# A change to a kernel

A Trainium2 kernel in Tile for eight cores. Each change is traced through the code before it is run; then its result is given, and at the end why.

## The inputs

From the reference program:

~~~python
D_MODEL = 1024
BATCH = 1
SEQ = 512
DEPTH = 1
CHUNK = 64
HEAD_DIM = 64
HA_Q = 8
HA_KV = 2
HA_GROUP = HA_Q // HA_KV
WINDOW = 128
WIN_CHUNKS = WINDOW // CHUNK
HB = 8
B_PAST_CHUNKS = 8
B_BAND = (B_PAST_CHUNKS + 1) * CHUNK
REL_CLIP = 256
T5_BUCKETS = 32
T5_MAX_DIST = 128
N_GROUPS = 4
EXPERTS_PER_GROUP = 8
EXPERT_FF = 256
TOP_K = 2
EPS = 1e-6
NEG = -1e30
N_BRANCH = 2
A_Q = HA_Q * HEAD_DIM
A_KV = HA_KV * HEAD_DIM
B_W = HB * HEAD_DIM
IN_COLS = A_Q + 2 * A_KV + 3 * B_W
SPLITS = (A_Q, A_Q + A_KV, A_Q + 2 * A_KV, A_Q + 2 * A_KV + B_W, A_Q + 2 * A_KV + 2 * B_W)
kernel_name = "hybrid_chunk_causal_swa_sink_relpos_hier_moe"
_drawn_inputs = setup_float32
def setup_float32(seed: int = 0) -> dict:
    key = jax.random.key(0)
    ks = jax.random.split(key, 24)
    f32 = jnp.float32
    nrm = lambda k, shape, scale: jax.random.normal(k, shape, f32) * scale
    L, D = DEPTH, D_MODEL
    return {
        "x": nrm(ks[0], (BATCH, SEQ, D), 1.0),
        "t5_table": nrm(ks[1], (T5_BUCKETS, HA_Q), 0.5),
        "mix_norm_g": 1.0 + nrm(ks[2], (L, D), 0.05),
        "w_in": nrm(ks[3], (L, D, IN_COLS), D ** -0.5),
        "attn_sinks": nrm(ks[4], (L, HA_Q), 0.5),
        "relpos_table": nrm(ks[5], (L, 2 * REL_CLIP + 1, HB), 0.5),
        "w_branch_a": nrm(ks[6], (L, A_Q, D), A_Q ** -0.5),
        "w_branch_b": nrm(ks[7], (L, B_W, D), B_W ** -0.5),
        "w_gate": nrm(ks[8], (L, D, N_BRANCH * D), D ** -0.5),
        "b_gate": nrm(ks[9], (L, N_BRANCH * D), 0.1),
        "w_out": nrm(ks[10], (L, D, D), D ** -0.5),
        "ffn_norm_g": 1.0 + nrm(ks[11], (L, D), 0.05),
        "w_router_group": nrm(ks[12], (L, D, N_GROUPS), D ** -0.5),
        "b_router_group": nrm(ks[13], (L, N_GROUPS), 0.01),
        "w_router_expert": nrm(ks[14], (L, D, N_GROUPS * EXPERTS_PER_GROUP), D ** -0.5),
        "b_router_expert": nrm(ks[15], (L, N_GROUPS * EXPERTS_PER_GROUP), 0.01),
        "w_expert_gate": nrm(ks[16], (L, N_GROUPS, EXPERTS_PER_GROUP, D, EXPERT_FF), D ** -0.5),
        "w_expert_up": nrm(ks[17], (L, N_GROUPS, EXPERTS_PER_GROUP, D, EXPERT_FF), D ** -0.5),
        "w_expert_down": nrm(ks[18], (L, N_GROUPS, EXPERTS_PER_GROUP, EXPERT_FF, D), EXPERT_FF ** -0.5),
        "final_norm_g": 1.0 + nrm(ks[19], (D,), 0.05),
    }
def setup_float32(seed=0):
    import zlib
    import numpy as np
    out = dict(_drawn_inputs(seed))
    spreads = {}
    factors = {'attn_sinks': 8.0, 'b_gate': 2.931, 'b_router_group': 10.859, 'b_router_expert': 3.198}
    for name, (base, spread) in spreads.items():
        noise = np.random.default_rng([zlib.crc32(name.encode()), seed]).standard_normal(out[name].shape)
        drawn = base * np.exp(spread * noise) if base else spread * noise
        out[name] = __import__('jax').numpy.asarray(drawn.astype(out[name].dtype))
    for name, factor in factors.items():
        out[name] = (out[name] * factor).astype(out[name].dtype)
    return out
def setup_inputs():
    return {k: jnp.asarray(v).astype(jnp.bfloat16) for k, v in setup_float32(0).items()}
~~~

## The kernel

This version passes the check below. Parts that the changes do not touch are left out, as marked.

~~~python
import numpy as np
import ml_dtypes
from concourse import bass, mybir
from concourse.libnrt import PhysicalAddress, logical_to_physical_core_id
from concourse.replica_groups import get_dma_mask_from_physical
BF = mybir.dt.bfloat16
F32 = mybir.dt.float32
I32 = mybir.dt.int32
G = [list(range(8))]
A8 = ("core_a", "core_b", "hbm")
ACT = mybir.ActivationFunctionType
ALU = mybir.AluOpType
AX = mybir.AxisListType
NEG = -1e30
EPS = 1e-6
CAP = 64
BIG = 2.0 ** 60
def input_shard_spec():
    return {
        "t5_table": (None, A8),
        "attn_sinks": (None, A8),
        "relpos_table": (None, None, A8),
        "w_gate": (None, None, A8),
        "b_gate": (None, A8),
    }
def t5_bucket(rel):
    n, ret = abs(rel), 16 if rel > 0 else 0
    return ret + (n if n < 8 else 8 + sum(n >= e for e in (12, 16, 23, 32, 46, 64, 91)))
def host_consts():
    hot = np.zeros((32, 384))
    for j in range(384):
        hot[t5_bucket(127 - j), j] = 1.0
    ident = np.eye(128)
    return [a.astype(ml_dtypes.bfloat16) for a in (np.concatenate([ident, ident[::-1]], axis=1), hot)]
def kernel(tc, ins, outs):
# ... lines 36 to 38 left out
    E = mybir.EngineType
    Sync, NoSync = mybir.DependencyClass.Sync, mybir.DependencyClass.NoSync
    with tc.sbuf_pool(name="sb", bufs=1) as pool, tc.psum_pool(name="ps", bufs=1) as pp:
        def sb(name, shape, dt=BF, tag=None, bufs=1):
            return pool.tile(list(shape), dt, name=name, tag=tag or name, bufs=bufs)
        def bank(name="m"):
            return pp.tile([128, 512], F32, name="m_" + name, tag="m", bufs=5)
        def obank(name):
            return pp.tile([128, 512], F32, name="o_" + name, tag="o", bufs=1)
        def tbank(name="t"):
            return pp.tile([128, 1024], BF, name="t_" + name, tag="t", bufs=2)
        def after(d, trig, why, cls=Sync):
            tc.add_manual_dep(d.ins, trig.ins.name, mybir.DependencyInfo(cls, mybir.DependencyReason.DATA), reason=why)
        gAll, oAll = [sb("gAll%d" % i, [128, 8, 64]) for i in range(2)], sb("oAll", [128, 8, 64])
        Hall = [sb("Hall%d" % i, [128, 8, n]) for i, n in enumerate((128, 384))]
        mall, wall, fall = sb("mall", [64, 8, 4]), sb("wall", [64, 8, 4]), sb("fall", [64, 8, 1])
        recv = [sb("recv%d" % i, [128, 8, 256]) for i in range(2)]
        OG = [sb("OG%d" % i, [128, 8, 256]) for i in range(2)]
        shared = [gAll[0][:], oAll[:], Hall[0][:], mall[:], wall[:], Hall[1][:]] + [r[:] for r in recv] + [o[:] for o in OG] + [fall[:], gAll[1][:]]
        with tc.manual_schedule(engines={E.SP, E.PE, E.Activation, E.DVE, E.Pool}), \
# ... lines 59 to 61 left out
            def send(i, dst, src, **kw):
                inc[i] = cc.remote_dma_broadcast_einops(dst, src, remote_sem=sem[i], **kw)
                return cc.last_trigger
            def receive(i):
                cc.wait_inc(sem[i], inc[i], acquire=[shared[i]])
            def exchange(i, dst, src, **kw):
                t = send(i, dst, src, **kw)
                receive(i)
                return t
# ... lines 71 to 87 left out
            ident, flip = cI[:, 0:128], cI[:, 128:256]
            nc.sync.dma_start(out=xs[:, 1, :], in_=xv[:, 1, :])
            nc.sync.dma_start(out=xs[:, 2, :], in_=xv[:, 2, :])
            nc.sync.dma_start(out=xs[:, 3, :], in_=xv[:, 3, :])
            pid = nc.sync.partition_id()
            wq = sb("wq", [128, 8, 6, 64])
            w_in = ins["w_in"][0].rearrange("(k p) n -> p k n", p=128)
            r64 = pid * 64
            g64 = (pid // 4) * 64
            offs = (r64, r64 + 768, g64 + 512, r64 + 1280, g64 + 640, r64 + 1792)
            def wqload(i):
                nc.sync.dma_start(out=wq[:, :, i, :], in_=w_in[:, :, bass.ds(offs[i], 64)])
            for i in (2, 3, 0, 1):
                wqload(i)
            wg = sb("wg", [128, 8, 256])
            nc.gpsimd.dma_start(out=ext[513:768].unsqueeze(1), in_=tab[0, 512:513, :].broadcast_to([255, 1]))
            sinkr, row0 = sb("sinkr", [128, 1]), sb("row0", [128, 128])
            nc.gpsimd.memset(sinkr[:], 0.0)
            nc.gpsimd.dma_start(out=sinkr[0:1, :], in_=ins["attn_sinks"][:, :])
            nc.gpsimd.dma_start(out=smr2[8:10, :], in_=ins["b_gate"][0].rearrange("(k p) -> k p", p=128))
            nc.gpsimd.dma_start(out=smr2[0:8, :], in_=ins["ffn_norm_g"][0].rearrange("(k p) -> k p", p=128))
            identF, pair0 = sb("identF", [128, 128], F32), sb("pair", [128, 2, 64], F32)
            nc.gpsimd.tensor_copy(identF[:], ident)
# ... lines 111 to 115 left out
            nc.vector.memset(warm[:], 0.0)
            def heat(n):
                wps = obank("warm")
                for _ in range(n):
                    nc.tensor.matmul(wps[:], lhsT=warm[:, 0:128], rhs=warm[:], start=True, stop=True)
# ... lines 121 to 123 left out
            gT = sb("gT", [128, 18], F32)
            def square(t):
                nc.scalar.activation(junk[:], xs[:, t, :], ACT.Square, scale=1.0 / 32, accum_out=ss[:, t:t + 1])
            def rstd(t):
                c = slice(t, t + 2)
                nc.gpsimd.tensor_scalar(rr[:, c], ss[:, c], EPS, None, op0=ALU.add)
                nc.gpsimd.tensor_tensor(rr[:, c], rr[:, c], mhalf[:].broadcast_to([128, 2]), op=ALU.pow)
            heat(5)
            gap = gT[:, 0:8].unsqueeze(2).broadcast_to([128, 8, 128])
            tps = {}
            def norm_a(t):
                na = 0 if t else 2
                tb = pp.tile([128, 1024], BF, name="xb", tag="m", bufs=5)
                ta = pp.tile([128, 1024], BF, name="xa", tag="m", bufs=5) if na else None
                tps[t] = (ta, tb, na)
                for k in range(8):
                    o = ta[:, k * 128:(k + 1) * 128] if k < na else tb[:, (k - na) * 128:(k - na + 1) * 128]
                    nc.tensor.transpose(o, xs[:, t, k * 128:(k + 1) * 128], ident)
            def norm_b(t):
                cols = slice(t * 128, t * 128 + 128)
                ta, tb, na = tps[t]
                for k in range(na):
                    nc.scalar.activation(hT[:, k, cols], ta[:, k * 128:(k + 1) * 128], ACT.Copy, scale=gT[:, k:k + 1])
                nc.vector.tensor_tensor(hT[:, na:, cols], tb[:, 0:(8 - na) * 128].rearrange("p (k n) -> p k n", n=128), gap[:, na:, :], op=ALU.mult)
            smp = tbank("sm")
            nc.tensor.transpose(smp[:, 0:8], smr[:], ident[0:8, 0:8])
            nc.vector.tensor_copy(gT[:, 0:8], smp[:, 0:8])
            norm_a(0)
            square(0)
            norm_b(0)
            norm_a(1)
            square(1)
            rstd(0)
            norm_b(1)
            norm_a(2)
            square(2)
            vps = bank("va")
            nc.tensor.matmul(vps[0:1, 0:384], lhsT=t5[:], rhs=hot[:], start=True, stop=True)
            va = sb("va", [1, 384])
            nc.scalar.activation(va[:], vps[0:1, 0:384], ACT.Copy)
            vext = tc.dram_tile([384], BF, name="vext")
            nc.gpsimd.dma_start(out=vext[:].unsqueeze(0), in_=va[:])
            norm_b(2)
            norm_a(3)
            square(3)
            norm_b(3)
            rstd(2)
            TB, TA = sb("TB", [128, 512]), sb("TA", [128, 256])
            eap, vap = ext[:], vext[:]
            nc.sync.dma_start(out=TB[:], in_=bass.AP(tensor=eap.tensor, offset=eap.offset + 129, ap=[[1, 128], [1, 512]]))
            wqload(4)
            wqload(5)
            nc.sync.dma_start(out=TA[:], in_=bass.AP(tensor=vap.tensor, offset=vap.offset, ap=[[1, 128], [1, 256]]))
            nc.sync.dma_start(out=wg[:], in_=ins["w_gate"][0].rearrange("(k p) n -> p k n", p=128))
            hbg = sb("hbg", [128, 2], F32)
            nc.gpsimd.memset(TB[0:64, 0:64], NEG)
            nc.gpsimd.memset(TA[0:64, 0:64], NEG)
            nc.gpsimd.memset(TA[64:128, 128:256], NEG)
            nc.gpsimd.memset(TA[0:64, 192:256], NEG)
            nc.gpsimd.tensor_tensor(pair0[:, 0], ident[:, 0:64], ident[:, 64:128], op=ALU.add)
            nc.gpsimd.tensor_scalar(pair0[:, 1], pair0[:, 0], 1.0 / 1024, None, op0=ALU.mult)
            nc.gpsimd.tensor_copy(pair0[:, 0], pair0[:, 1])
            quad = sb("quad", [128, 4, 32], F32)
            for q in range(4):
                nc.gpsimd.tensor_tensor(quad[:, q], pair0[:, 0, 0:32], pair0[:, 0, 32:64], op=ALU.add)
            quad = quad[:].rearrange("p a b -> p (a b)")
# ... lines 190 to 193 left out
            for i in range(2):
                nc.gpsimd.affine_select(out=tri[:, i, :], in_=ones[:, 0:64], pattern=[[1, 64]], compare_op=ALU.is_ge, fill=0.0,
                                        base=0, channel_multiplier=-1)
                nc.gpsimd.tensor_scalar(dup[:, i, :], ident[0:64, 0:64], 1024.0, None, op0=ALU.mult)
            nc.gpsimd.iota(iota[:], pattern=[[1, 64], [0, 4]], base=1, channel_multiplier=0, allow_small_or_imprecise_dtypes=True)
            tri, dup, ones = tri[:].rearrange("p a b -> p (a b)"), dup[:].rearrange("p a b -> p (a b)"), ones[:]
            wab = sb("wab", [128, 8, 1024])
            d = nc.sync.dma_start(out=wab[0:64], in_=ins["w_branch_a"][0].rearrange("(r p) n -> p r n", p=64))
            nc.sync.dma_start(out=wab[64:128], in_=ins["w_branch_b"][0].rearrange("(r p) n -> p r n", p=64))
            wo = sb("wo", [128, 8, 1024])
            wov = ins["w_out"][0].rearrange("(k p) n -> p k n", p=128)
            xres, gg = sb("xres", [128, 512]), sb("gg", [128, 256])
            wre, wrg, rb = sb("wre", [128, 8, 32]), sb("wrg", [128, 8, 4]), sb("rb", [64, 36])
            for h in range(2):
                hs = slice(h * 64, h * 64 + 64)
                c = slice(h * 512, h * 512 + 512)
                nc.sync.dma_start(out=xres[hs, :], in_=x[0, bass.ds(pid * 64, 64), c])
            nc.sync.dma_start(out=wrg[:], in_=ins["w_router_group"][0].rearrange("(p k) n -> p k n", k=8))
            nc.sync.dma_start(out=wre[:], in_=ins["w_router_expert"][0].rearrange("(p k) n -> p k n", k=8))
            nc.sync.dma_start(out=rb[:, 0:4], in_=ins["b_router_group"][:, :].broadcast_to([64, 4]))
            nc.sync.dma_start(out=rb[:, 4:36], in_=ins["b_router_expert"][:, :].broadcast_to([64, 32]))
            nc.sync.dma_start(out=wo[:, 0:4], in_=wov[:, 0:4])
            nc.sync.dma_start(out=wo[:, 4:6], in_=wov[:, 4:6])
            wge, wue, wde = sb("wge", [128, 8, 4, 256]), sb("wue", [128, 8, 4, 256]), sb("wde", [128, 2, 4, 1024])
            def wload(name, e):
                dst = {"w_expert_gate": wge, "w_expert_up": wue, "w_expert_down": wde}[name]
                src = ins[name][0].rearrange("g e (k p) n -> (g e) p k n", p=128)
                return nc.sync.dma_start(out=dst[:, :, e, :], in_=src[bass.ds(pid * 4 + e, 1)].squeeze(0))
            wr = sb("wr", [128, 8, 36])
            nc.gpsimd.tensor_scalar(wr[:, :, 0:4], wrg[:], BIG, None, op0=ALU.mult)
            nc.gpsimd.tensor_scalar(rb[:, 0:4], rb[:, 0:4], BIG, None, op0=ALU.mult)
            nc.gpsimd.tensor_copy(wr[:, :, 4:36], wre[:])
            Rs = sb("Rs", [128, 512], F32)
            def spread(t0):
                p = bank("R")
                c = slice(t0 * 128, t0 * 128 + 256)
                for t in range(t0, t0 + 2):
                    nc.tensor.matmul(p[:, (t - t0) * 128:(t - t0) * 128 + 128], lhsT=rr[:, t:t + 1].broadcast_to([128, 128]), rhs=identF[:],
                                     start=True, stop=True)
                nc.scalar.activation(Rs[:, c], p[:, 0:256], ACT.Copy)
            def small_t():
                p = tbank("sm2")
                nc.tensor.transpose(p[:, 0:10], smr2[:], ident[0:10, 0:10])
                nc.vector.tensor_copy(gT[:, 8:18], p[:, 0:10])
                nc.gpsimd.tensor_scalar(hbg[:], gT[:, 16:18], 0.5, None, op0=ALU.mult)
            qT, kT, vv = sb("qT", [128, 512]), sb("kT", [128, 512]), sb("vv", [128, 4, 128])
            pk = {}
            def kproj(t):
                if t % 2 == 0:
                    pk[t] = bank("k")
                o = pk[t - t % 2][:, (t % 2) * 128:(t % 2) * 128 + 128]
                for k in range(8):
                    nc.tensor.matmul(o, lhsT=wq[:, k, 2:4, :], rhs=hT[:, k, t * 128:t * 128 + 128], start=k == 0, stop=k == 7)
            def kout(t):
                c = slice(t * 128, t * 128 + 256)
                nc.vector.tensor_tensor(kT[:, c], pk[t][:, 0:256], Rs[:, c], op=ALU.mult)
            def qproj(t0, n):
                p = bank("q")
                cols = slice(t0 * 128, (t0 + n) * 128)
                for k in range(8):
                    nc.tensor.matmul(p[:, 0:n * 128], lhsT=wq[:, k, 0:2, :], rhs=hT[:, k, cols], start=k == 0, stop=k == 7)
                nc.vector.scalar_tensor_tensor(qT[:, cols], p[:, 0:n * 128], 0.125, Rs[:, cols], op0=ALU.mult, op1=ALU.mult)
            def vproj(t0, n):
                p = pp.tile([128, 512], F32, name="v", tag="t", bufs=2)
                for t in range(t0, t0 + n):
                    o = p[:, (t - t0) * 128:(t - t0 + 1) * 128]
                    for k in range(8):
                        nc.tensor.matmul(o, lhsT=hT[:, k, t * 128:t * 128 + 128], rhs=wq[:, k, 4:6, :], start=k == 0, stop=k == 7)
                for t in range(t0, t0 + n):
                    nc.vector.tensor_scalar(vv[:, t, :], p[:, (t - t0) * 128:(t - t0 + 1) * 128], rr[:, t:t + 1], None, op0=ALU.mult)
# ... lines 264 to 280 left out
            def rowmax(t):
                sA, sB, na, nb, t0 = st[t]
                nc.vector.tensor_reduce(nm[:, t, 0:1], sA[:, 0:na + 1], axis=AX.X, op=ALU.max, negate=True)
                nc.vector.tensor_reduce(nm[:, t, 1:2], sB[:, 0:nb], axis=AX.X, op=ALU.max, negate=True)
            def expo(t):
                sA, sB, na, nb, t0 = st[t]
                PA = pool.tile([128, 258], BF, name="PA", tag="PA", bufs=4)
                PB = pool.tile([128, 512], BF, name="PB", tag="PB", bufs=4)
                nc.scalar.activation(PA[:, 0:na + 1], sA[:, 0:na + 1], ACT.Exp, bias=nm[:, t, 0:1], accum_out=den[:, t, 0:1])
                nc.scalar.activation(PB[:, 0:nb], sB[:, 0:nb], ACT.Exp, bias=nm[:, t, 1:2], accum_out=den[:, t, 1:2])
                st[t] = st[t] + (PA, PB)
            def probs_t(t):
                sA, sB, na, nb, t0, PA, PB = st[t]
                n = (na + nb) // 128
                tp = tbank("P")
                for j in range(n):
                    src = PA[:, j * 128:(j + 1) * 128] if j * 128 < na else PB[:, j * 128 - na:(j + 1) * 128 - na]
                    nc.tensor.transpose(tp[:, j * 128:(j + 1) * 128], src, ident)
                PT = pool.tile([128, 768], BF, name="PT", tag="PT", bufs=3)
                nc.vector.tensor_copy(PT[:, 0:n * 128], tp[:, 0:n * 128])
                nc.vector.reciprocal(rec[:, t, :], den[:, t, :])
                st[t] = st[t] + (PT,)
            Ob = {}
            def pv(t):
                sA, sB, na, nb, t0, PA, PB, PT = st[t]
                if not Ob:
                    Ob[0] = obank("O")
                O = Ob[0][:, t * 128:t * 128 + 128]
                for j in range(na // 128):
                    nc.tensor.matmul(O[:, 0:64], lhsT=PT[:, j * 128:(j + 1) * 128], rhs=vv[:, t0 + j, 0:64],
                                     start=j == 0, stop=j == na // 128 - 1)
                for j in range(t + 1):
                    nc.tensor.matmul(O[:, 64:128], lhsT=PT[:, na + j * 128:na + (j + 1) * 128], rhs=vv[:, j, 64:128],
                                     start=j == 0, stop=j == t)
                osb = pool.tile([128, 128], BF, name="osb", tag="osb", bufs=4)
                nc.vector.tensor_tensor(osb[:].rearrange("p (a d) -> p a d", a=2), O.rearrange("p (a d) -> p a d", a=2),
                                        rec[:, t, :].unsqueeze(2).broadcast_to([128, 2, 64]), op=ALU.mult)
                st[t] = st[t] + (osb,)
            def o_t(ts):
                tp = tbank("o")
                for t in ts:
                    nc.tensor.transpose(tp[:, t * 128:t * 128 + 128], st[t][-1][:], ident)
                cols = slice(min(ts) * 128, max(ts) * 128 + 128)
                return nc.scalar.activation(oT[:, cols], tp[:, cols], ACT.Copy)
            gate = sb("gate", [128, 2, 512])
            gps = {}
            def gmm(b, ks, lo=0, hi=512):
                if (b, lo) not in gps:
                    gps[b, lo] = bank("g")
                for k in ks:
                    nc.tensor.matmul(gps[b, lo][:, lo:hi], lhsT=wg[:, k, b * 128:(b + 1) * 128], rhs=hT[:, k, lo:hi], start=k == 0, stop=k == 7)
            def gact(b, parts):
                gt = pool.tile([128, 512], BF, name="gt", tag="gt", bufs=2)
                gr = pool.tile([128, 512], F32, name="gr", tag="gr", bufs=1)
                for lo, hi in parts:
                    c = slice(lo, hi)
                    nc.vector.tensor_tensor(gr[:, c], gps[b, lo][:, c], Rs[:, c], op=ALU.mult)
                    nc.scalar.activation(gt[:, c], gr[:, c], ACT.Tanh, bias=hbg[:, b:b + 1], scale=0.5)
                for lo, hi in parts:
                    c = slice(lo, hi)
                    last = nc.vector.tensor_scalar(gate[:, b, c], gt[:, c], 0.5, 0.5, op0=ALU.mult, op1=ALU.add)
                return last
# ... lines 343 to 356 left out
            expo(3)
            expo(2)
            vproj(2, 2)
            scores(1)
            scores(0)
            rowmax(1)
            rowmax(0)
            probs_t(3)
            expo(1)
            vproj(0, 2)
            probs_t(2)
            expo(0)
            pv(3)
            gmm(0, range(0, 1))
            probs_t(1)
            pv(2)
            gmm(0, range(1, 2))
            probs_t(0)
            pv(1)
            gmm(0, range(2, 3))
            pv(0)
            o_t([3, 2, 1])
            gmm(0, range(3, 4))
            last_o = o_t([0])
            small_t()
            gmm(0, range(4, 8))
            gact_first = gact(0, [(0, 512)])
            gmm(1, range(0, 8), 0, 256)
            gmm(1, range(0, 8), 256, 512)
            exchange(1, oAll[:], oT[:].rearrange("p (S f) -> p S f", S=8), rearrange="R p S f -> S p R f")
            exchange(0, gAll[0][:], gate[:, 0].rearrange("p (S f) -> p S f", S=8), rearrange="R p S f -> S p R f")
            gact_last = gact(1, [(0, 256), (256, 512)])
            exchange(11, gAll[1][:], gate[:, 1].rearrange("p (S f) -> p S f", S=8), rearrange="R p S f -> S p R f")
            d = nc.sync.dma_start(out=wo[:, 6:8], in_=wov[:, 6:8])
            after(d, last_o, "with E1")
            d = wload("w_expert_gate", 0)
            after(d, gact_first, "with E0")
            d = wload("w_expert_up", 0)
            after(d, gact_last, "with the second E0")
            wload("w_expert_gate", 1)
            wload("w_expert_up", 1)
            wload("w_expert_gate", 2)
            WT, wrf = sb("WT", [36, 128, 8]), sb("wrf", [128, 8, 36], F32)
            def router_rows():
                wtp = tbank("wt")
                for k in range(8):
                    nc.tensor.transpose(wtp[0:36, k * 128:(k + 1) * 128], wr[:, k, :], ident)
                nc.scalar.activation(WT[:].rearrange("n p k -> n k p"), wtp[0:36, :].rearrange("n (k p) -> n k p", k=8), ACT.Copy)
            def router_weights():
                wtf = WT[:].rearrange("n p k -> n (p k)")
                wtq = tbank("wq")
                for k in range(8):
                    nc.tensor.transpose(wtq[:, k * 36:(k + 1) * 36], wtf[:, k * 128:(k + 1) * 128], ident[0:36, 0:36])
                nc.vector.tensor_tensor(wrf[:], wtq[:, 0:288].rearrange("p (k n) -> p k n", k=8),
                                        gT[:, 8:16].unsqueeze(2).broadcast_to([128, 8, 36]), op=ALU.mult)
            heat(1)
            ys = sb("ys", [128, 2, 512])
            mA, mB, mg = sb("mA", [128, 512]), sb("mB", [128, 512]), sb("mg", [128, 512])
            for q in range(2):
                ya, yb = bank("ya"), bank("yb")
                for i in range(4):
                    nbk = 2 * i + q
                    for r in range(8):
                        for lo, y in ((0, ya), (64, yb)):
                            nc.tensor.matmul(y[:, i * 64:(i + 1) * 64], lhsT=wab[lo:lo + 64, r, nbk * 128:(nbk + 1) * 128],
                                             rhs=oAll[lo:lo + 64, r, :], start=r == 0, stop=r == 7)
                c = slice(q * 256, q * 256 + 256)
                nc.scalar.activation(ys[:, 0, c], ya[:, 0:256], ACT.Copy)
                nc.scalar.activation(ys[:, 1, c], yb[:, 0:256], ACT.Copy)
            router_rows()
            for q in range(2):
                c = slice(q * 256, q * 256 + 256)
                gq = gAll[q][:].rearrange("p a f -> p (a f)")
                nc.vector.tensor_tensor(mA[:, c], ys[:, 0, c], gq[:, 0:256], op=ALU.mult)
# ... lines 431 to 433 left out
            for k in range(8):
                if k == 5:
                    router_weights()
                for h in range(2):
                    nc.tensor.matmul(xp[h * 64:h * 64 + 64, :], lhsT=mg[:, k * 64:(k + 1) * 64], rhs=wo[:, (k % 4) * 2 + k // 4, h * 512:(h + 1) * 512],
                                     start=k == 0, stop=k == 7)
            heat(2)
            x2 = sb("x2", [128, 512], F32)
            for q in range(2):
                c = slice(q * 256, q * 256 + 256)
                nc.vector.tensor_tensor(x2[:, c], xp[:, c], xres[:, c], op=ALU.add)
            for i in range(2):
# ... lines 446 to 449 left out
            for q in range(2):
                c = slice(q * 256, q * 256 + 256)
                xt_ps = bank("x2T")
                for j in range(2):
                    nc.tensor.transpose(xt_ps[:, j * 128:(j + 1) * 128], x2[:, (q * 2 + j) * 128:(q * 2 + j + 1) * 128], identF)
                nc.scalar.activation(junk[:, c], x2[:, c], ACT.Square, accum_out=sq[:, q:q + 1])
                nc.vector.tensor_copy(x2T[:, q * 2:q * 2 + 2, :].rearrange("p a f -> p (a f)"), xt_ps[:, 0:256])
            lgp, r2p = bank("lg"), bank("r2")
            r2, ms2 = sb("r2", [128, 1], F32), sb("ms2", [128, 1], F32)
            def lgmm(j, first, last):
                for h in range(2):
                    nc.tensor.matmul(lgp[0:64, 0:36], lhsT=x2T[:, j, h * 64:h * 64 + 64], rhs=wrf[:, h * 4 + j, :],
                                     start=first and h == 0, stop=last and h == 1)
# ... lines 463 to 469 left out
            hb = sb("hb", [128, 512])
            nc.scalar.activation(hb[:, 0:128], x2[:, 0:128], ACT.Copy, scale=r2[:])
            exchange(2, Hall[0][:], hb[:, 0:128], repeat="R p f -> S p R f")
            nc.scalar.activation(hb[:, 128:512], x2[:, 128:512], ACT.Copy, scale=r2[:])
            H = slice(0, 64)
            lg = sb("lg", [64, 36], F32)
            nc.vector.scalar_tensor_tensor(lg[:], lgp[H, 0:36], r2[H], rb[:], op0=ALU.mult, op1=ALU.add)
            ngm = sb("ngm", [64, 2], F32)
            nc.vector.tensor_reduce(ngm[:, 0:1], lg[:, 0:4], axis=AX.X, op=ALU.max, negate=True)
            em = sb("em", [64, 32], F32)
            nc.vector.scalar_tensor_tensor(em[:].rearrange("p (g e) -> p g e", g=4), lg[:, 0:4].unsqueeze(2).broadcast_to([64, 4, 8]),
                                           ngm[:, 0:1], lg[:, 4:36].rearrange("p (g e) -> p g e", g=4), op0=ALU.add, op1=ALU.add)
            v8 = sb("v8", [64, 8], F32)
            nc.vector.max(v8[:], em[:])
            mmine, wmine = sb("mmine", [64, 32]), sb("wmine", [64, 32])
            mm = nc.vector.tensor_scalar(mmine[:], em[:], v8[:, 1:2], None, op0=ALU.is_ge)
            exchange(3, mall[:], mmine[:].rearrange("p (S e) -> p S e", S=8), rearrange="R p S e -> S p R e")
            exchange(5, Hall[1][:], hb[:, 128:512], repeat="R p f -> S p R f")
            d = wload("w_expert_up", 2)
            after(d, mm, "with E3")
            for q in range(4):
                nc.sync.dma_start(out=gg[q * 32:q * 32 + 32, :],
                                  in_=ins["final_norm_g"][q * 256:q * 256 + 256].unsqueeze(0).broadcast_to([32, 256]))
            nv1 = sb("nv1", [64, 1], F32)
            nc.vector.tensor_scalar(nv1[:], v8[:, 0:1], -1.0, None, op0=ALU.mult)
            ge, zg = sb("ge", [64, 4], F32), sb("zg", [64, 1], F32)
            nc.vector.tensor_scalar(ngm[:, 1:2], ngm[:, 0:1], 1.0 / BIG, None, op0=ALU.mult)
            nc.scalar.activation(ge[:], lg[:, 0:4], ACT.Exp, bias=ngm[:, 1:2], scale=1.0 / BIG, accum_out=zg[:])
            ex = sb("ex", [64, 32], F32)
            nc.scalar.activation(ex[:], em[:], ACT.Exp, bias=nv1[:])
            heat(9)
            pos = bank("pos")
            mf = mall[:].rearrange("p r e -> p (r e)")
            nc.tensor.matmul(pos[:, 0:32], lhsT=tri, rhs=mf, start=True, stop=False)
            nc.tensor.matmul(pos[:, 0:32], lhsT=dup, rhs=mf, start=False, stop=False)
            for r in range(7):
                nc.tensor.matmul(pos[:, (r + 1) * 4:32].rearrange("p (r e) -> p r e", e=4), lhsT=ones,
                                 rhs=mall[:, r:r + 1, :].broadcast_to([64, 7 - r, 4]), start=False, stop=r == 6)
            pb = sb("pb", [128, 8, 4])
            nc.vector.tensor_scalar(pb[:].rearrange("p r e -> p (r e)"), pos[:, 0:32], -1024.0, None, op0=ALU.add)
            Sel = sb("Sel", [128, 8, 64, 4])
            io = iota[:].unsqueeze(1).broadcast_to([128, 2, 64, 4])
            for q in range(4):
                nc.vector.tensor_tensor(Sel[:, 2 * q:2 * q + 2], io, pb[:, 2 * q:2 * q + 2, :].unsqueeze(2).broadcast_to([128, 2, 64, 4]),
                                        op=ALU.is_equal)
            wx, s2 = sb("wx", [64, 32], F32), sb("s2", [64, 1], F32)
            nc.vector.scalar_tensor_tensor(wx[:], em[:], v8[:, 1:2], ex[:], op0=ALU.is_ge, op1=ALU.mult, accum_out=s2[:])
            zz = sb("zz", [64, 1], F32)
            nc.vector.tensor_tensor(zz[:], s2[:], zg[:], op=ALU.mult)
            nc.vector.reciprocal(zz[:], zz[:])
            wm = nc.vector.tensor_scalar(wmine[:], wx[:], zz[:], 0.5, op0=ALU.mult, op1=ALU.mult)
            exchange(4, wall[:], wmine[:].rearrange("p (S e) -> p S e", S=8), rearrange="R p S e -> S p R e")
            for i, (n, e) in enumerate([("w_expert_gate", 3), ("w_expert_up", 3)] + [("w_expert_down", e) for e in range(4)]):
                d = wload(n, e)
                if i == 0:
                    after(d, wm, "with E4")
            XT = sb("XT", [128, 8, 4, 64], tag="big0")
            SelW = sb("SelW", [64, 8, 64, 4])
            for j in range(4):
                xb = [bank("x0"), bank("x1")]
                for r in range(8):
                    for h in range(2):
                        nc.tensor.matmul(xb[h][:, 0:256], lhsT=Hall[min(j, 1)][h * 64:h * 64 + 64, r, max(j - 1, 0) * 128:max(j - 1, 0) * 128 + 128],
                                         rhs=Sel[h * 64:h * 64 + 64, r, :, :].rearrange("p c e -> p e c"), start=r == 0, stop=r == 7)
                for h in range(2):
                    k = h * 4 + j
                    dst = XT[:, k, :, :].rearrange("p e c -> p (e c)")
                    if h:
                        nc.vector.tensor_scalar(dst, xb[h][:, 0:256], gT[:, 8 + k:9 + k], None, op0=ALU.mult)
                    else:
                        nc.scalar.activation(dst, xb[h][:, 0:256], ACT.Copy, scale=gT[:, 8 + k:9 + k])
            ovf, om = sb("ovf", [64, 1]), sb("om", [64, 1], F32)
            nc.vector.tensor_reduce(om[:], pb[0:64].rearrange("p r e -> p (r e)"), axis=AX.X, op=ALU.max)
            nc.vector.tensor_scalar(ovf[:], om[:], CAP + 0.5, None, op0=ALU.is_ge)
            exchange(10, fall[:], ovf[:], repeat="R p f -> S p R f")
            SelT = sb("SelT", [128, 2, 8, 64])
            for q in range(4):
                q2 = slice(2 * q, 2 * q + 2)
                nc.vector.tensor_tensor(SelW[:, q2], Sel[0:64, q2], wall[:, q2, :].unsqueeze(2).broadcast_to([64, 2, 64, 4]), op=ALU.mult)
            def sel_t():
                tpS = tbank("S")
                for pr in range(2):
                    for r in range(8):
                        c0 = (pr * 8 + r) * 64
                        for e2 in range(2):
                            nc.tensor.transpose(tpS[e2 * 64:e2 * 64 + 64, c0:c0 + 64], SelW[:, r, :, pr * 2 + e2], ident[0:64, 0:64])
                nc.scalar.activation(SelT[:].rearrange("p a r f -> p (a r f)"), tpS[:], ACT.Copy)
            hsl = sb("hsl", [128, 4, 2, 64])
            for e in range(4):
                pgu = bank("gu")
                for i, w in enumerate((wge, wue)):
                    for f in range(2):
                        o = pgu[:, (i * 2 + f) * 64:(i * 2 + f + 1) * 64]
                        for k in range(8):
                            nc.tensor.matmul(o, lhsT=w[:, k, e, f * 128:(f + 1) * 128], rhs=XT[:, k, e, :], start=k == 0, stop=k == 7)
                if e == 2:
                    sel_t()
                th = pool.tile([128, 128], F32, name="th", tag="th", bufs=2)
                nc.scalar.activation(th[:], pgu[:, 0:128], ACT.Tanh, scale=0.5)
                sg = pool.tile([128, 128], F32, name="sg", tag="sg", bufs=2)
                nc.vector.scalar_tensor_tensor(sg[:], th[:], 1.0, pgu[:, 0:128], op0=ALU.add, op1=ALU.mult)
                nc.vector.tensor_tensor(hsl[:, e].rearrange("p f c -> p (f c)"), sg[:], pgu[:, 128:256], op=ALU.mult)
            Y = sb("Y", [128, 2, 2, 512], tag="big2")
            def down(pr, pc):
                yp = bank("y") if pr else pp.tile([128, 512], F32, name="y", tag="t", bufs=2)
                for f in range(2):
                    for e2 in range(2):
                        e = pr * 2 + e2
                        nc.tensor.matmul(yp[e2 * 64:e2 * 64 + 64, :], lhsT=hsl[:, e, f, :],
# ... lines 579 to 584 left out
                else:
                    nc.scalar.activation(dst, ypv, ACT.Copy)
            part = sb("part", [128, 2, 8, 256], tag="big1")
            def comb(cp, u, s, pr):
                for i in range(2):
                    for c4 in range(4):
                        nc.tensor.matmul(cp[c4 * 32:c4 * 32 + 32, i * 256:i * 256 + 256], lhsT=SelT[:, pr, s + i, u * 32:u * 32 + 32],
                                         rhs=Y[:, pr, c4 // 2, (c4 % 2) * 256:(c4 % 2) * 256 + 256], start=pr == 0 and i == 0,
                                         stop=pr == 1 and i == 1, tile_position=(0, c4 * 32))
# ... lines 594 to 603 left out
            nc.vector.tensor_copy(flag[:], fmax[0:1])
            nc.vector.tensor_scalar(keep[:], fmax[:], 0.5, None, op0=ALU.is_lt)
            for u in range(2):
                for i in range(4):
# ... lines 608 to 610 left out
                    comb(cp, u, 2 * i, 1)
                    dst = part[:, u, 2 * i:2 * i + 2, :].rearrange("p s f -> p (s f)")
                    if i % 2:
                        nc.scalar.activation(dst, cp[:], ACT.Copy, scale=keep[:])
                    else:
                        nc.vector.tensor_scalar(dst, cp[:], keep[:], None, op0=ALU.mult)
                send(6 + u, recv[u][:], part[:, u], rearrange="R p S f -> S p R f")
            fv = nc.values_load(flag[0:1, 0:1], min_val=0, max_val=64)
            with tc.If(fv > 0):
                wfp = bank("wf")
                nc.tensor.matmul(wfp[:, 0:32], lhsT=dup, rhs=wmine[:], start=True, stop=True)
                wf = sb("wf", [128, 32], F32)
                nc.vector.tensor_scalar(wf[:], wfp[:, 0:32], 1.0 / 1024, None, op0=ALU.mult)
                hO = sb("hO", [128, 8, 64])
                hp = tbank("hO")
                for j in range(4):
                    nc.tensor.transpose(hp[:, j * 128:(j + 1) * 128], hb[:, j * 128:(j + 1) * 128], ident)
                for k in range(8):
                    c0 = (k % 4) * 128 + (k // 4) * 64
                    nc.vector.tensor_scalar(hO[:, k, :], hp[:, c0:c0 + 64], gT[:, 8 + k:9 + k], None, op0=ALU.mult)
                with tc.For_i(0, 32) as e:
                    for name, dst in (("w_expert_gate", wge), ("w_expert_up", wue), ("w_expert_down", wde)):
                        src = ins[name][0].rearrange("g e (k p) n -> (g e) p k n", p=128)
                        nc.sync.dma_start(out=dst[:, :, 0, :], in_=src[bass.ds(e, 1)].squeeze(0))
                    pgu = bank("gu")
                    for i, w in enumerate((wge, wue)):
                        for f in range(2):
                            o = pgu[:, (i * 2 + f) * 64:(i * 2 + f + 1) * 64]
                            for k in range(8):
                                nc.tensor.matmul(o, lhsT=w[:, k, 0, f * 128:(f + 1) * 128], rhs=hO[:, k, :], start=k == 0, stop=k == 7)
                    th = pool.tile([128, 128], F32, name="th", tag="th", bufs=2)
                    nc.scalar.activation(th[:], pgu[:, 0:128], ACT.Tanh, scale=0.5)
                    sg = pool.tile([128, 128], F32, name="sg", tag="sg", bufs=2)
                    nc.vector.scalar_tensor_tensor(sg[:], th[:], 1.0, pgu[:, 0:128], op0=ALU.add, op1=ALU.mult)
                    nc.vector.tensor_tensor(hsl[:, 0].rearrange("p f c -> p (f c)"), sg[:], pgu[:, 128:256], op=ALU.mult)
                    yp = pp.tile([128, 512], F32, name="y", tag="t", bufs=2)
                    for f in range(2):
                        for h in range(2):
                            nc.tensor.matmul(yp[h * 64:h * 64 + 64, :], lhsT=hsl[:, 0, f, :],
                                             rhs=wde[:, f, 0, h * 512:(h + 1) * 512], start=f == 0, stop=f == 1)
                    nc.vector.scalar_tensor_tensor(x2[:], yp[:], wf[:, bass.ds(e, 1)], x2[:], op0=ALU.mult, op1=ALU.add)
            for u in range(2):
                receive(6 + u)
# ... lines 654 to 657 left out
            def residual(u):
                for c4 in range(4):
                    r0 = (c4 // 2) * 64 + u * 32
                    nc.tensor.matmul(ps3[u][c4 * 32:c4 * 32 + 32, 0:256], lhsT=identF[:, r0:r0 + 32],
                                     rhs=x2[:, (c4 % 2) * 256:(c4 % 2) * 256 + 256], start=True, stop=False, tile_position=(0, c4 * 32))
            def total(u, rs):
                for r in rs:
                    nc.tensor.matmul(ps3[u][:, 0:256], lhsT=ident, rhs=recv[u][:, r, :], start=False, stop=r == 7)
# ... lines 666 to 668 left out
            for u in range(2):
                if u:
                    total(1, range(8))
                nc.scalar.activation(junk[:, 0:256], ps3[u][:, 0:256], ACT.Square, accum_out=sq3[:, u:u + 1])
                nc.tensor.matmul(r3p[u][:, 0:1], lhsT=quad, rhs=sq3[:, u:u + 1], start=True, stop=True)
                nc.vector.tensor_scalar(ms3[:, u:u + 1], r3p[u][:, 0:1], EPS, None, op0=ALU.add)
                nc.gpsimd.tensor_tensor(r3[:, u:u + 1], ms3[:, u:u + 1], mhalf[:], op=ALU.pow)
                nc.vector.scalar_tensor_tensor(ob[:, u], ps3[u][:, 0:256], r3[:, u:u + 1], gg[:], op0=ALU.mult, op1=ALU.mult)
# ... lines 677 to 686 left out
            for u in range(2):
                for c4 in range(4):
                    (nc.scalar if c4 % 2 and u else nc.sync).dma_start(out=ov[u, c4], in_=OG[u][c4 * 32:c4 * 32 + 32])
~~~

## The check

Each version is built for the chip and then run in the instruction-level simulator with its race detector on. The run must end, and the outputs must be finite and agree with the reference within bounds. A version can fail by a data race, a semaphore race, a deadlock, NaN or inf, wrong values, a read of memory that it has not written, or a refusal by the build. The simulator fills memory that was never written with NaN and refuses most reads of bytes that still belong to an earlier tile. Tile gives a tile its slot at its first write; tiles of one tag take their slots in the order in which the code first writes them, while other ready work may be reordered; a deadlock over slots is found when the kernel is built. The race detector takes semaphore waits and drains, with what follows from them, as order. Queue order serves between TensorE's matmuls and transposes, except in the row-tile case below; on another engine it does not order a compute instruction's write after an earlier compute instruction's read, whatever the distance. It also counts as data races, when nothing orders them, two engines on one PSUM bank and 32-partition quadrant, reads included; two matmuls from different row tiles of one tiling mode into one bank and quadrant; and two Pool instructions in which different Q7 cores both read or both write the same 16 partitions, the cores being counted from each operand's start partition. A wait on an engine's compute instruction covers its earlier compute instructions. Most reads of SBUF or PSUM bytes last written under another tensor's name are refused, padding included.

## Change 1, to the kernel above

~~~diff
--- before.py
+++ after.py
@@ -156,13 +156,13 @@
             rstd(0)
             norm_b(1)
             norm_a(2)
-            square(2)
             vps = bank("va")
             nc.tensor.matmul(vps[0:1, 0:384], lhsT=t5[:], rhs=hot[:], start=True, stop=True)
             va = sb("va", [1, 384])
             nc.scalar.activation(va[:], vps[0:1, 0:384], ACT.Copy)
             vext = tc.dram_tile([384], BF, name="vext")
             nc.gpsimd.dma_start(out=vext[:].unsqueeze(0), in_=va[:])
+            square(2)
             norm_b(2)
             norm_a(3)
             square(3)
@@ -173,8 +173,8 @@
             nc.sync.dma_start(out=TB[:], in_=bass.AP(tensor=eap.tensor, offset=eap.offset + 129, ap=[[1, 128], [1, 512]]))
             wqload(4)
             wqload(5)
+            nc.sync.dma_start(out=wg[:], in_=ins["w_gate"][0].rearrange("(k p) n -> p k n", p=128))
             nc.sync.dma_start(out=TA[:], in_=bass.AP(tensor=vap.tensor, offset=vap.offset, ap=[[1, 128], [1, 256]]))
-            nc.sync.dma_start(out=wg[:], in_=ins["w_gate"][0].rearrange("(k p) n -> p k n", p=128))
             hbg = sb("hbg", [128, 2], F32)
             nc.gpsimd.memset(TB[0:64, 0:64], NEG)
             nc.gpsimd.memset(TA[0:64, 0:64], NEG)
@@ -366,20 +366,20 @@
             vproj(0, 2)
             probs_t(2)
             expo(0)
+            gmm(0, range(0, 2))
             pv(3)
-            gmm(0, range(0, 1))
+            gmm(0, range(2, 3))
             probs_t(1)
             pv(2)
-            gmm(0, range(1, 2))
+            gmm(0, range(3, 4))
             probs_t(0)
             pv(1)
-            gmm(0, range(2, 3))
+            gmm(0, range(4, 6))
             pv(0)
             o_t([3, 2, 1])
-            gmm(0, range(3, 4))
+            gmm(0, range(6, 8))
             last_o = o_t([0])
             small_t()
-            gmm(0, range(4, 8))
             gact_first = gact(0, [(0, 512)])
             gmm(1, range(0, 8), 0, 256)
             gmm(1, range(0, 8), 256, 512)
@@ -409,7 +409,6 @@
                     nc.tensor.transpose(wtq[:, k * 36:(k + 1) * 36], wtf[:, k * 128:(k + 1) * 128], ident[0:36, 0:36])
                 nc.vector.tensor_tensor(wrf[:], wtq[:, 0:288].rearrange("p (k n) -> p k n", k=8),
                                         gT[:, 8:16].unsqueeze(2).broadcast_to([128, 8, 36]), op=ALU.mult)
-            heat(1)
             ys = sb("ys", [128, 2, 512])
             mA, mB, mg = sb("mA", [128, 512]), sb("mB", [128, 512]), sb("mg", [128, 512])
             for q in range(2):
@@ -481,6 +480,9 @@
                                            ngm[:, 0:1], lg[:, 4:36].rearrange("p (g e) -> p g e", g=4), op0=ALU.add, op1=ALU.add)
             v8 = sb("v8", [64, 8], F32)
             nc.vector.max(v8[:], em[:])
+            nv1 = sb("nv1", [64, 1], F32)
+            nc.gpsimd.tensor_scalar(ngm[:, 1:2], ngm[:, 0:1], 1.0 / BIG, None, op0=ALU.mult)
+            nc.gpsimd.tensor_scalar(nv1[:], v8[:, 0:1], -1.0, None, op0=ALU.mult)
             mmine, wmine = sb("mmine", [64, 32]), sb("wmine", [64, 32])
             mm = nc.vector.tensor_scalar(mmine[:], em[:], v8[:, 1:2], None, op0=ALU.is_ge)
             exchange(3, mall[:], mmine[:].rearrange("p (S e) -> p S e", S=8), rearrange="R p S e -> S p R e")
@@ -490,13 +492,18 @@
             for q in range(4):
                 nc.sync.dma_start(out=gg[q * 32:q * 32 + 32, :],
                                   in_=ins["final_norm_g"][q * 256:q * 256 + 256].unsqueeze(0).broadcast_to([32, 256]))
-            nv1 = sb("nv1", [64, 1], F32)
-            nc.vector.tensor_scalar(nv1[:], v8[:, 0:1], -1.0, None, op0=ALU.mult)
             ge, zg = sb("ge", [64, 4], F32), sb("zg", [64, 1], F32)
-            nc.vector.tensor_scalar(ngm[:, 1:2], ngm[:, 0:1], 1.0 / BIG, None, op0=ALU.mult)
             nc.scalar.activation(ge[:], lg[:, 0:4], ACT.Exp, bias=ngm[:, 1:2], scale=1.0 / BIG, accum_out=zg[:])
             ex = sb("ex", [64, 32], F32)
             nc.scalar.activation(ex[:], em[:], ACT.Exp, bias=nv1[:])
+            wx, s2 = sb("wx", [64, 32], F32), sb("s2", [64, 1], F32)
+            nc.vector.scalar_tensor_tensor(wx[:], em[:], v8[:, 1:2], ex[:], op0=ALU.is_ge, op1=ALU.mult, accum_out=s2[:])
+            wm = nc.gpsimd.tensor_scalar(wmine[:], wx[:], s2[:], zg[:], op0=ALU.divide, op1=ALU.divide)
+            exchange(4, wall[:], wmine[:].rearrange("p (S e) -> p S e", S=8), rearrange="R p S e -> S p R e")
+            for i, (n, e) in enumerate([("w_expert_gate", 3), ("w_expert_up", 3)] + [("w_expert_down", e) for e in range(4)]):
+                d = wload(n, e)
+                if i == 0:
+                    after(d, wm, "with E4")
             heat(9)
             pos = bank("pos")
             mf = mall[:].rearrange("p r e -> p (r e)")
@@ -512,20 +519,16 @@
             for q in range(4):
                 nc.vector.tensor_tensor(Sel[:, 2 * q:2 * q + 2], io, pb[:, 2 * q:2 * q + 2, :].unsqueeze(2).broadcast_to([128, 2, 64, 4]),
                                         op=ALU.is_equal)
-            wx, s2 = sb("wx", [64, 32], F32), sb("s2", [64, 1], F32)
-            nc.vector.scalar_tensor_tensor(wx[:], em[:], v8[:, 1:2], ex[:], op0=ALU.is_ge, op1=ALU.mult, accum_out=s2[:])
-            zz = sb("zz", [64, 1], F32)
-            nc.vector.tensor_tensor(zz[:], s2[:], zg[:], op=ALU.mult)
-            nc.vector.reciprocal(zz[:], zz[:])
-            wm = nc.vector.tensor_scalar(wmine[:], wx[:], zz[:], 0.5, op0=ALU.mult, op1=ALU.mult)
-            exchange(4, wall[:], wmine[:].rearrange("p (S e) -> p S e", S=8), rearrange="R p S e -> S p R e")
-            for i, (n, e) in enumerate([("w_expert_gate", 3), ("w_expert_up", 3)] + [("w_expert_down", e) for e in range(4)]):
-                d = wload(n, e)
-                if i == 0:
-                    after(d, wm, "with E4")
             XT = sb("XT", [128, 8, 4, 64], tag="big0")
             SelW = sb("SelW", [64, 8, 64, 4])
+            SelT = sb("SelT", [128, 2, 8, 64])
+            def sel_w(q):
+                q2 = slice(2 * q, 2 * q + 2)
+                nc.vector.tensor_tensor(SelW[:, q2], Sel[0:64, q2], wall[:, q2, :].unsqueeze(2).broadcast_to([64, 2, 64, 4]), op=ALU.mult)
             for j in range(4):
+                if j < 2:
+                    sel_w(2 * j)
+                    sel_w(2 * j + 1)
                 xb = [bank("x0"), bank("x1")]
                 for r in range(8):
                     for h in range(2):
@@ -542,10 +545,6 @@
             nc.vector.tensor_reduce(om[:], pb[0:64].rearrange("p r e -> p (r e)"), axis=AX.X, op=ALU.max)
             nc.vector.tensor_scalar(ovf[:], om[:], CAP + 0.5, None, op0=ALU.is_ge)
             exchange(10, fall[:], ovf[:], repeat="R p f -> S p R f")
-            SelT = sb("SelT", [128, 2, 8, 64])
-            for q in range(4):
-                q2 = slice(2 * q, 2 * q + 2)
-                nc.vector.tensor_tensor(SelW[:, q2], Sel[0:64, q2], wall[:, q2, :].unsqueeze(2).broadcast_to([64, 2, 64, 4]), op=ALU.mult)
             def sel_t():
                 tpS = tbank("S")
                 for pr in range(2):
@@ -553,7 +552,8 @@
                         c0 = (pr * 8 + r) * 64
                         for e2 in range(2):
                             nc.tensor.transpose(tpS[e2 * 64:e2 * 64 + 64, c0:c0 + 64], SelW[:, r, :, pr * 2 + e2], ident[0:64, 0:64])
-                nc.scalar.activation(SelT[:].rearrange("p a r f -> p (a r f)"), tpS[:], ACT.Copy)
+                nc.scalar.activation(SelT[:].rearrange("p a r f -> p (a r f)"), tpS[:], ACT.Copy, scale=0.5)
+            sel_t()
             hsl = sb("hsl", [128, 4, 2, 64])
             for e in range(4):
                 pgu = bank("gu")
@@ -562,8 +562,6 @@
                         o = pgu[:, (i * 2 + f) * 64:(i * 2 + f + 1) * 64]
                         for k in range(8):
                             nc.tensor.matmul(o, lhsT=w[:, k, e, f * 128:(f + 1) * 128], rhs=XT[:, k, e, :], start=k == 0, stop=k == 7)
-                if e == 2:
-                    sel_t()
                 th = pool.tile([128, 128], F32, name="th", tag="th", bufs=2)
                 nc.scalar.activation(th[:], pgu[:, 0:128], ACT.Tanh, scale=0.5)
                 sg = pool.tile([128, 128], F32, name="sg", tag="sg", bufs=2)
@@ -620,7 +618,7 @@
                 wfp = bank("wf")
                 nc.tensor.matmul(wfp[:, 0:32], lhsT=dup, rhs=wmine[:], start=True, stop=True)
                 wf = sb("wf", [128, 32], F32)
-                nc.vector.tensor_scalar(wf[:], wfp[:, 0:32], 1.0 / 1024, None, op0=ALU.mult)
+                nc.vector.tensor_scalar(wf[:], wfp[:, 0:32], 0.5 / 1024, None, op0=ALU.mult)
                 hO = sb("hO", [128, 8, 64])
                 hp = tbank("hO")
                 for j in range(4):
~~~

### Trace

1. Inventory, in diff order.
- `square(2)` moves behind the `va` copy: `junk`, `ss[:,2]`, ACT order.
- The `wg` load goes ahead of the `TA` load on SP.
- The `gmm(0, ..)` slices are regrouped around `pv` and `probs_t`: tag `m`, `wg`, `hT`.
- `heat(1)` goes: tag `o`.
- `nv1` and `ngm[:,1:2]` move to Pool, ahead of exchange 3.
- `wx`, `s2`, `wm`, exchange 4 and six `wload`s move ahead of `heat(9)`. `wm` becomes a Pool double divide; `zz` and a factor 0.5 go.
- `SelT` is declared earlier, and `sel_w` is called in the `XT` loop.
- `sel_t()` runs before the expert loop, with `scale=0.5`.
- The fallback `wf` takes `0.5 / 1024`.

2. Does `square(2)` still precede its reader? `rstd(2)` reads `ss[:, 2:4]` after `square(3)`, which follows `square(2)`. `rstd(0)` reads columns 0 and 1 only. ACT now runs the `va` copy first, and that needs the `vps` matmul, which PE issues after `norm_a(2)`. Tag `m` up to there: `na` is 2 only for t=0, so xa and xb for t=0, one for t=1, one for t=2, then `va`: five tiles in five slots. The next, for t=3, takes a slot of t=0, whose readers in `norm_b(0)` are earlier. Nothing in that chain needs `square(2)`, so no cycle forms.

3. SP order. `TA` reads `vext`, written by a Pool-issued DMA from `va`. `wg` reads only an input. Could `wg` reach its reader late? The first `gmm` reads the tile `wg[:, k, ...]`, and the access history makes it wait for the load's full completion. The memsets on `TA` are written after its load in either order, so NEG still lands over loaded data. Closed.

4. The `gmm` ranges: (0,2), (2,3), (3,4), (4,6), (6,8) give k = 0..7 once each. `start` is true only at k=0, `stop` only at k=7. Does an interleaved start clear the sum? The Trainium skill's PSUM page says a first matmul clears bits of its own 2 KiB bank. `pv` writes tag `o`, the transposes write tag `t`, and g sits in tag `m`, so the banks differ.

5. Slots for g. It is first written before `pv(3)` now, after `expo(0)`. The printed `m` writers before it, scores banks included, have their exps written earlier than the new line. `pv(3)` takes no `m` tile, so the order inside tag `m` is unchanged. The scores body is left out; of its calls, `scores(1)` and `scores(0)` are printed. `small_t` still fills `hbg` and `gT[:,8:18]` before `gact(0)`, and all eight k of g precede `gact(0)`.

6. `heat(1)` removed. Tag `o` has one slot: warm, then O, then the warm tile of `heat(2)`. Dropping one tile leaves a shorter chain. Its matmuls read `warm` and feed nothing, and no receive or wait is removed with them.

7. Pool `nv1` and `ngm`. `ngm[:,0:1]` comes from the DVE reduce and `v8` from `max`; both are written earlier in the text, so cross-engine waits are generated. `nv1` is now allocated before its write. Operands are fp32 SBUF from partition 0, 64 rows, and none is PSUM, which Pool could not read. ACT reads `ngm[:,1:2]` and `nv1` as biases after both writes. `em`'s read of `ngm[:,0:1]` is a different column.

8. Is the new `wm` legal and ordered? `nc.gpsimd.tensor_scalar(wmine[:], wx[:], s2[:], zg[:], op0=ALU.divide, op1=ALU.divide)`: input [64,32] fp32, two [64,1] fp32 scalars of one dtype, bf16 output, all SBUF at partition 0. Is a divide decoded on Pool? The Trainium skill does not say; Pool already runs `pow` in `rstd`, which shows only that non-trivial ALU operations exist there. This stays a small residual. `s2` is written by DVE's `accum_out`, `zg` by ACT's, both earlier in the text, so the dependencies are drawn.

9. Q7 cores. Every operand of the three new Pool instructions starts at partition 0, so core k takes rows 16k to 16k+15 in each. No two cores meet on the same 16 partitions, and `wm` reads nothing that a different core wrote.

10. Values. The top entry of `ex` is exp(0)=1, so `s2` is at least 1; `zg` is likewise at least 1. No division by zero. Old `wmine` = 0.5·wx/(s2·zg); new is wx/s2/zg. The main path goes `wall` to `SelW` to `SelT`, scaled by 0.5 on the copy. Halving is exact apart from subnormals. The fallback reads `wmine` through `dup` (1024) and now multiplies by 0.5/1024. Its `hsl` still lacks the 0.5 of the silu, so both readers regain the factor exactly once.

11. Exchange 4 ahead of `pos`. Order of sends and receives before: 3, 5, 4, 10. After: 3, 5, 4, 10. Can a core wait on a peer that waits on it? Its send needs `wm`, from `em`, `ex`, `s2` and `zg`, none of which reads `mall`, `wall` or `Sel`. If the receives of 3 and 5 stand on Pool before `wm`, the peers' sends for those depend on no `wm`. Semaphore creation is left out, but `sem[i]`, `inc[i]` and `shared[4]` = `wall` keep their pairing.

12. Weight loads. `after(d, wm, ..)` now names a Pool instruction with a Sync edge. `wload` fills slice e=3 of `wge` and `wue`, and `wde`, which have their own tags; only experts read them later. The SP wait on Pool closes, since `wm` needs none of those loads.

13. `sel_w`. j=0 calls q=0 and q=1, j=1 calls q=2 and q=3, j=2 and j=3 none, so `SelW` rows r=0..7 are all written. q=3 reads `Sel[0:64, 6:8]` and `wall[:, 6:8]`. `Sel` is complete before the loop and `wall` is acquired in exchange 4. Both inputs start at partition 0, so the two-quadrant DVE hang does not arise.

14. `sel_t()` early. `tpS` is [128,1024] bf16, one bank, tag `t`. It was first written at e=2, before any `down` call, whose definition follows the loop; it still sits after `wq` and before the y tiles. The transposes read `SelW` after all four `sel_w`. `SelT` is allocated before. The ACT copy reads the whole bank: c0 runs 0..960 in 64s for both partition halves, so no unwritten byte is read.

15. Weighing. No fault was found on the printed lines. The riskiest new access is Pool's read of `s2` and `zg` followed by the send of `wmine`; generated dependencies, from DVE's and ACT's accumulator writes to `wm` and from `wm` to the send, close it. The unresolved part is whether the builder takes the Pool divide with two pointer scalars. The forecast is a pass, with a build refusal as the main alternative.

Verdict before the run: it passes the check (chance of passing: 86 in 100).

### Result

The version was refused by the build.

~~~text
AssertionError: tensor_scalar on nc.gpsimd: op0=divide and op1=divide must each be one of bypass, add, subtract, mult, max, min, is_equal, is_gt, is_ge, is_le, is_lt, the Pool engine's TENSOR_SCALAR op set (neuron-cc: NCC_IXCG966 "Instruction engine check failed (Pool)"; a bit-vector op pair is a Vector-engine-only form there, NCC_IBIR766). not_equal and the bit-vector ops run on nc.vector.tensor_scalar; divide, pow, mod and abs_max on neither engine's tensor_scalar
~~~

## Trying a fix

The message refuses a `tensor_scalar` on `nc.gpsimd` whose op0 and op1 are both divide. Only one printed line matches: `wm = nc.gpsimd.tensor_scalar(wmine[:], wx[:], s2[:], zg[:], ...)`, set by the change. Steps 8 and 15 left this open; a `pow` in `tensor_tensor` says nothing about the `tensor_scalar` set. The message bars divide on the Vector engine's `tensor_scalar` too, so moving the line is no cure. The two other new Pool lines, `ngm[:, 1:2]` and `nv1`, use mult, which is listed. A repair must supply wx/(s2·zg) without divide and without the 0.5 that `sel_t` and `wf` now apply. The earlier `zz` product and `nc.vector.reciprocal` built before; a Pool multiply by `zz` then keeps `wm` on Pool and exchange 4 early.

~~~diff
--- before.py
+++ after.py
@@ -499,5 +499,8 @@
             wx, s2 = sb("wx", [64, 32], F32), sb("s2", [64, 1], F32)
             nc.vector.scalar_tensor_tensor(wx[:], em[:], v8[:, 1:2], ex[:], op0=ALU.is_ge, op1=ALU.mult, accum_out=s2[:])
-            wm = nc.gpsimd.tensor_scalar(wmine[:], wx[:], s2[:], zg[:], op0=ALU.divide, op1=ALU.divide)
+            zz = sb("zz", [64, 1], F32)
+            nc.vector.tensor_tensor(zz[:], s2[:], zg[:], op=ALU.mult)
+            nc.vector.reciprocal(zz[:], zz[:])
+            wm = nc.gpsimd.tensor_tensor(wmine[:], wx[:], zz[:].broadcast_to([64, 32]), op=ALU.mult)
             exchange(4, wall[:], wmine[:].rearrange("p (S e) -> p S e", S=8), rearrange="R p S e -> S p R e")
             for i, (n, e) in enumerate([("w_expert_gate", 3), ("w_expert_up", 3)] + [("w_expert_down", e) for e in range(4)]):
~~~

Both divides are gone; the Pool line is now a `tensor_tensor` mult with a broadcast input; `rstd` already uses a Pool `tensor_tensor` with a broadcast input, there with `pow`. The product `s2`·`zg` is at least 1, and the single 0.5 stays in each reader. `zz` costs one fp32 per partition, as before the change. All operands start at partition 0, and `wx` and `zz` give Pool ordinary waits on DVE. The main risk is a fault elsewhere in the large reordering that the refusal hid, such as a slot or race error; none was found. Chance of passing: 87 in 100.

The patched version passed the check.

The run confirms that the version builds and passes with the quotient formed from a product, a Vector reciprocal and a Pool multiply; the patched version was not run on a chip. The patch cures the fault. It gives up doing the normalisation in one Pool instruction, since two short Vector instructions return, but `wm` stays on Pool and exchange 4 stays early. The last multiply could also stand on Vector, where the base version had it.

## Why change 1 failed

The rule that decides the case is the builder's check of `tensor_scalar`, as its message gives it: both operations must come from the set that the engine's own form of the instruction takes, and divide is in neither engine's. Order, slots and values play no part. Before the change these lines had no divide: they multiplied `s2` by `zg`, called `nc.vector.reciprocal(zz[:], zz[:])`, and multiplied by `zz` and 0.5.

On a chip. The build refuses this version, so no program exists and nothing reaches a chip.

The trace in hindsight. Step 8 quoted the right line and asked the right question, "Is a divide decoded on Pool?", but left it as "a small residual". It pointed to `pow` in `rstd`. That line is `nc.gpsimd.tensor_tensor(..., op=ALU.pow)`, another instruction with its own operation set; the message excludes pow from `tensor_scalar` too. The printed code gave a warning: every Pool `tensor_scalar` printed in the kernel before the change uses add or mult, powers go through Pool `tensor_tensor`, and the lines being replaced took a reciprocal and multiplied. That is a sign of a restricted set, not proof; the set itself appears in the message.

Step 15 repeated the doubt, tied it to the two pointer scalars, which the message does not object to, and still forecast a pass. The patched version uses a broadcast `zz` in a `tensor_tensor`, so its run does not test pointer scalars on Pool.

Step 11 allowed, as an "if", for receives that "stand on Pool before `wm`". By default `cc.wait_inc` executes nothing and holds no engine; this core's later accesses of the acquired buffer wait. The conclusion about `wm` survives, since it reads none of those buffers.

To carry over. When a change introduces an ALU operation new to an instruction form, here divide in a Pool `tensor_scalar`, check it against the set for that exact engine and instruction; its neighbour `pow` in a Pool `tensor_tensor` shows nothing about it.
